# A change to a kernel

A Trainium2 kernel in raw Bass. Each change is traced through the code before it is run; then its result is given, and at the end why.

## The inputs

From the reference program:

~~~python
D_MODEL = 1024
BATCH = 1
SEQ = 512
DEPTH = 1
DEC_BATCH = 8
DEC_SEQ = 16
PAST_LEN = 512
CHUNK = 64
N_MEM = 256
EPS = 1e-6
GDN_HEADS = 4
GDN_DK = 128
GDN_DV = 128
GDN_CONV = 4
GDN_QK = GDN_HEADS * GDN_DK
GDN_V = GDN_HEADS * GDN_DV
GDN_CONV_DIM = 2 * GDN_QK + GDN_V
SC_DIM = 256
SC_GROUPS = 4
SC_CONV = 3
SB_HEADS = 4
SB_DH = 64
SB_W = SB_HEADS * SB_DH
SB_BLOCK = 128
D_MIX = GDN_V + SC_DIM + SB_W
IN_SIZES = (GDN_QK, GDN_QK, GDN_V, GDN_V, GDN_HEADS, GDN_HEADS,
            SC_DIM, SC_DIM, SC_DIM, SB_W, SB_W, SB_W)
D_IN = 2 * GDN_QK + 2 * GDN_V + 2 * GDN_HEADS + 3 * SC_DIM + 3 * SB_W
MEM_HEADS = 4
MEM_DH = 128
MEM_W = MEM_HEADS * MEM_DH
D_FF = 2816
FFN_CONV = 3
kernel_name = "hybrid_streaming_encoder_step"
F32 = jnp.float32
~~~

The reference program's inputs, by name, type and shape:

~~~text
x_prompt: float32 [1, 512, 1024]
x_sample: float32 [8, 16, 1024]
mem_prompt: float32 [1, 256, 1024]
state_gdn: float32 [1, 8, 4, 128, 128]
cache_gdn_conv: float32 [1, 8, 3, 1536]
cache_sc_conv: float32 [1, 8, 2, 256]
cache_sb_k: float32 [1, 8, 512, 4, 64]
cache_sb_v: float32 [1, 8, 512, 4, 64]
cache_mem_k: float32 [1, 8, 256, 4, 128]
cache_mem_v: float32 [1, 8, 256, 4, 128]
cache_ffn_conv: float32 [1, 8, 2, 2816]
norm_mix_g: float32 [1, 1024]
w_in: float32 [1, 1024, 3592]
gdn_conv_w: float32 [1, 4, 1536]
gdn_A_log: float32 [1, 4]
gdn_dt_bias: float32 [1, 4]
gdn_norm_g: float32 [1, 128]
sc_conv_w: float32 [1, 3, 256]
sc_norm_g: float32 [1, 256]
sb_norm_g: float32 [1, 256]
w_mix_out: float32 [1, 1024, 1024]
norm_mem_g: float32 [1, 1024]
mem_in_norm_g: float32 [1, 1024]
w_mq: float32 [1, 1024, 512]
w_mk: float32 [1, 1024, 512]
w_mv: float32 [1, 1024, 512]
mq_norm_g: float32 [1, 128]
mk_norm_g: float32 [1, 128]
w_mo: float32 [1, 512, 1024]
norm_ffn_g: float32 [1, 1024]
w_gate: float32 [1, 1024, 2816]
w_up: float32 [1, 1024, 2816]
ffn_conv_w: float32 [1, 3, 2816]
w_down: float32 [1, 2816, 1024]
~~~

## The kernel

This version passes the check below. Parts that the changes do not touch are left out, as marked.

~~~python
import concourse.bass as bass
from concourse import mybir
from contextlib import ExitStack
F32 = mybir.dt.float32
F32R = mybir.dt.float32r
ALU = mybir.AluOpType
ACT = mybir.ActivationFunctionType
AX = mybir.AxisListType
P = 128
D_MODEL, SEQ, DEC_BATCH, DEC_SEQ, PAST_LEN = 1024, 512, 8, 16, 512
KD = D_MODEL // P
TOK = SEQ + DEC_BATCH * DEC_SEQ
PT = SEQ // P
NT = TOK // P
HALF = TOK // 2
N_MEM, EPS = 256, 1e-6
HEADS, DK = 4, 128
GDN_DIM = 3 * HEADS * DK
SC_DIM, SB_W, SB_DH = 256, 256, 64
# ... lines 20 to 24 left out
CKCOL = SCOL + 3 * SC_DIM + SB_W
PAD = 3
NEG = -1.0e30
RING = 6
BLK = 2048
# ... lines 30 to 32 left out
X_PARTS = 4
# ... lines 34 to 42 left out
EARLY = 1152
ARENA = 16512
R0 = ARENA
R1 = R0 + NT * D_MODEL * 4
R2 = R1 + 2 * KD * TOK * 4
RF = R2 + 5 * BLK * 4
R3 = R2 + 6 * BLK * 4
CQ = R3 + 16 * TOK * 4
KT = CQ + 2 * TOK * 4
YB = KT + 2 * TOK * 4
TILE = 2048
DEEP = 3
FIRST = 3
R5 = R3 + FT * TOK * 4
def hybrid_step(nc, A, O):
    ctx = ExitStack()
    with ctx:
        at_r5 = [R5]
        def at(name, shape, offset, dt=F32):
            return nc.alloc_sbuf_tensor_at(name, shape, dt, offset=offset)
# ... lines 63 to 73 left out
        xres = at("xres", [P, NT, D_MODEL], R0)
        mhi = at("mhi", [P, KD, N_MEM], EARLY, F32R)
        memT = at("memT", [P, KD, N_MEM], RF)
        mlo = at("mlo", [P, KD, N_MEM], RF, F32R)
        scr = [at(f"scr{n}", [P, HEADS, P], R0 + 2048 * n) for n in range(10)]
        att_a = [at(f"att_a{n}", [P, 640], R0 + 5152 * n) for n in range(DEEP)]
        att_m = [at(f"att_m{n}", [P, 648], R0 + 5152 * n + 2560) for n in range(DEEP)]
        att_t = [t[:, 0:640] for t in att_m]
        hhi = at("hhi", [P, KD, TOK], R1, F32R)
        hlo = at("hlo", [P, KD, TOK], R1 + KD * TOK * 4, F32R)
        junk_mk = at("junk_mk", [P, HEADS, P], R3)
        SLOT = (EARLY, EARLY + 4096, EARLY + 8192, R0 + 5152 * DEEP, RF, RF + 4096,
                R3 + 12 * TOK * 4, R3 + 12 * TOK * 4 + 4096)
        kTs = [at(f"kTs{n}", [P, 2, 512], SLOT[(0, 1, 4, 5)[n % 4]]) for n in range(DEC_BATCH)]
        vraw = [at(f"vraw{n}", [P, 4, 256], SLOT[(2, 3, 6, 7)[n % 4]]) for n in range(DEC_BATCH)]
        qbl = at("qbl", [P, 2, DEC_BATCH, 32], EARLY + 12288)
        ovs = [at(f"ovs{n}", [P, P], EARLY + 14336 + 512 * n) for n in range(2)]
        XT = [at(f"XT{n}", [P, HEADS, P], EARLY + TILE * n) for n in range(NT)]
        qkD = [at(f"qkD{n}", [P, HEADS, P], EARLY + TILE * (NT + n) if n < 2 else RF + TILE * (n - 2)) for n in range(NT)]
        LT = [at(f"LT{n}", [P, HEADS, P], R5 + TILE * n) for n in range(NT)]
        BT = TILE // 2
        XTb = [at(f"XTb{n}", [P, HEADS, BLOCK], R0 + TILE * (1, 1, 3, 3, 5)[n] + BT * (n % 2)) for n in range(NT)]
        Xb = [at(f"Xb{n}", [P, HEADS, BLOCK], R0 + TILE * (7, 7, 9, 9, 5)[n] + BT * (n % 2 if n < PT else 1)) for n in range(NT)]
# ... lines 97 to 99 left out
        mkraw = [at(f"mkraw{n}", [P, 2, 512], R1 + 12288 + 4096 * n if n < 7 else EARLY) for n in range(DEC_BATCH)]
        kmT = [at(f"kmT{n}", [P, HEADS, N_MEM], EARLY + 4096 * n if n < 3 else R5 + 3328 + 4096 * (n - 3) if n < 5
# ... lines 102 to 108 left out
        mxhi = at("mxhi", [P, KD, TOK], R3 + 4 * TOK * 4, F32R)
        mxlo = at("mxlo", [P, KD, TOK], R1, F32R)
        sqA = [at(f"sqA{n}", [P, TOK], EARLY + 2560 * n) for n in range(2)]
        rA = [at(f"rA{n}", [P, TOK], EARLY + 5120 + 2560 * n) for n in range(2)]
        gT = at("gT", [8, TOK], YB)
        sqM = [at(f"sqM{n}", [P, TOK], R3 + 30720 + 2560 * n) for n in range(2)]
        rM = [at(f"rM{n}", [P, TOK], R3 + 35840 + 2560 * n) for n in range(2)]
        wraw = [at(f"wraw{n}", [P, BLK], R2 + BLK * 4 * n) for n in range(3)]
        wlo = [at(f"wlo{n}", [P, BLK], R2 + BLK * 4 * n, F32R) for n in range(3)]
        whi = [at(f"whi{n}", [P, BLK], R2 + BLK * 4 * (3 + n), F32R) for n in range(2)]
        qkvz = at("qkvz", [P, 16, TOK], R3)
        cq = at("cq", [P, 2, TOK], CQ)
# ... lines 121 to 129 stand in the diff
        gmem = at("gmem", [P, D_MODEL], R3 + 30720)
        xn2 = [at(f"xn2{n}", [P, D_MODEL], R3 + 34816 + 4096 * n) for n in range(2)]
        junk2 = at("junk2", [P, D_MODEL], R3 + 43008)
        gffn = at("gffn", [P, D_MODEL], R3 + 47104)
        probs = [at(f"probs{n}", [P, HEADS, N_MEM], R3 + 30720 + 4096 * n) for n in range(2)]
        probT = [at(f"probT{n}", [P, HEADS, 2, P], R3 + 38912 + 4096 * n) for n in range(2)]
        qz = [at(f"qz{n}", [P, HEADS, P], (EARLY + 12288, R5 + 11520)[n]) for n in range(2)]
        oms = at("oms", [P, HEADS, P], R3 + 30720)
        mkout = at("mkout", [P, 2, 512], R3 + 51200)
        pz = [at(f"pz{n}", [P, HEADS, 2, P], RF + 2 * TILE * n) for n in range(2)]
        act = at("act", [P, FT, TOK], R3)
        first_hi, first_lo = [at(f"first_{n}", [P, FIRST, TOK], EARLY + FIRST * TOK * 4 * i, F32R) for i, n in enumerate(("hi", "lo"))]
        ckv = keep("ckv", [P, NT, 512])
# ... lines 143 to 153 left out
        ident = keep("ident", [P, P])
        ones = keep("ones", [P, P])
# ... lines 156 to 165 left out
        w8hi = keep("w8hi", [P, KD, 8], F32R)
        w8lo = keep("w8lo", [P, KD, 8], F32R)
# ... lines 168 to 174 left out
        w8raw, cacheT, cacheS = lane("w8", KD, 8), lane("cacheT", 12, 24), lane("cacheS", 2, 16)
# ... lines 176 to 178 left out
        gains = keep("gains", [P, 2, KD])
# ... lines 180 to 191 left out
        flanes = at("flanes", [P, FT * 19], R5)
        fcw = flanes[:, 0:FT * 3].rearrange("p (a b) -> p a b", b=3)
        cacheF = flanes[:, FT * 3:FT * 19].rearrange("p (a b) -> p a b", b=16)
        fcst = at("fcst", [P, FT, 18], R5 + 1696)
        assert at_r5[0] <= 229344, at_r5[0]
        bank = [ctx.enter_context(nc.psum_tensor(f"bank{b}", [P, 512], F32)) for b in range(8)]
        bank_full = [sem(f"bank_full{b}") for b in range(8)]
# ... lines 199 to 205 stand in the diff
            "lt_ready", "xt0_ready", "xb_ready", "xt_zero", "lb_ready", "lm_ready", "kd_ready", *[f"vc_loaded{n}" for n in range(DEC_BATCH)],
            *[f"kc_loaded{n}" for n in range(DEC_BATCH)], "yb_ready", "apart_zero", "apart_ready", "A_ready", "q_blocks", "st_loaded", "vm_ready", "sqf_ready", "rf_ready", "y_ready",
            "yhi_ready", "ylo_ready", "xres_loaded", "gm_loaded", "f_loaded", "qsq_ready", "qr_ready", "qm_ready",
            "max_ready", "prob_ready", *[f"mc_loaded{n}" for n in range(DEC_BATCH)],
            *[f"mv_loaded{n}" for n in range(DEC_BATCH)], "om_hi", "qz_ready", "ffn_conv", "ffn_silu", "ahi_ready",
            "alo_ready", "out_sb", "out_mk", "out_mv", "out_rows", "out_frows", "out_pstate", "out_sstate",
            "out_y", "dve_chain", "act_chain", "pool_chain")}
# ... lines 213 to 220 left out
        def act_slots(n):
            j = n % (FIRST + KD)
            return (first_hi[:, j, :], first_lo[:, j, :]) if j < FIRST else (hhi[:, j - FIRST, :], hlo[:, j - FIRST, :])
# ... lines 224 to 237 left out
        rings = {"all": tuple(range(8)), "main": (0, 1, 2, 3, 4, 5), "long": (6, 7), "bulk": (0, 1, 2), "woven": (3, 4, 5), "few": (0, 1), "out": (0, 1, 2, 3, 4), "sums": (5, 6, 7), "tail": (5, 6, 7, 0, 1, 2, 3, 4), "gdn": (2, 3, 4, 5, 6, 7)}
# ... lines 239 to 242 left out
        def filled(eng, key):
            b, n = use[key]
            eng.wait_ge(bank_full[b], n)
            return b
        def evacuated(eng, key):
            b, n = use[key]
            eng.wait_ge(bank_free[b], n)
# ... lines 250 to 255 left out
        def lo_cut(eng, i):
            mine = sum(on_dve(j) == on_dve(i) for j in range(i + 1))
            eng.wait_ge(s["w_lo_dve" if on_dve(i) else "w_lo_ready"], mine)
# ... lines 259 to 265 left out
        def cols(w, c0, n=256):
            blocks.append((w[:, c0:c0 + n].rearrange("(k p) c -> p k c", p=P), KD, n))
# ... lines 268 to 271 left out
        B_CK = [rows(A["w_in"], k, 4, CKCOL) for k in (0, 4)]
# ... lines 273 to 285 left out
        def wv(t, i):
            _, nk, n = blocks[i]
            return t[i % len(t)][:, 0:nk * n].rearrange("p (k c) -> p k c", k=nk)
# ... lines 289 to 293 left out
        GN = (4, 5, 6, 7, 0, 1, 2, 3)
# ... lines 295 to 305 left out
        def _(pe):
            T = nc.tensor
            def take(key, long=False, at=None):
                at = "long" if long else at or ring[0]
                b = rings[at][ring_at[at] % len(rings[at])]
                ring_at[at] += 1
                turns[b] += 1
                use[key] = (b, turns[b])
                if turns[b] > 1:
                    pe.wait_ge(bank_free[b], turns[b] - 1)
                return b
            def done(ins, key):
                ins.then_inc(bank_full[use[key][0]], 1)
# ... lines 319 to 322 left out
            def across(name, i, hi, lo, cs=(0, 1)):
                lo_cut(pe, i)
                wh, wl = wv(whi, i), wv(wlo, i)
                for c in cs:
                    keys = [(name, c, h) for h in range(2)]
                    bs = [take(k) for k in keys]
# ... lines 329 to 370 left out
            def down(name, half, blks, left, tiles, ready=None, behind=lambda i: None):
                keys = [(name, half, t) for t in range(tiles)]
                bs = [take(k) for k in keys]
                nk = sum(blocks[i][1] for i in blks)
                k = 0
                for i in blks:
                    lo_cut(pe, i)
                    wh, wl = wv(whi, i), wv(wlo, i)
                    for kk in range(blocks[i][1]):
                        if ready:
                            ready(half, k)
                        hi, lo = left(half, k)
                        for t in range(tiles):
                            o = bank[bs[t]][:, :]
                            T.matmul(o, hi[:, t * P:(t + 1) * P], wh[:, kk, :], start=(k == 0), stop=False)
                            T.matmul(o, hi[:, t * P:(t + 1) * P], wl[:, kk, :], start=False, stop=False)
                            ins = T.matmul(o, lo[:, t * P:(t + 1) * P], wh[:, kk, :], start=False, stop=(k == nk - 1))
                            if k == nk - 1:
                                done(ins, keys[t])
                        if k < nk - 1:
                            step(ins, (name, half, k))
                        else:
                            ends[(name, half, k)] = ("bank", keys[-1])
                        k += 1
                    ends[i] = ends[(name, half, k - 1)]
                    behind(i)
            def rows_tiles(name, half, blks, left, ts):
                bs = [take((name, half, t)) for t in ts]
                k = 0
                nk = sum(blocks[i][1] for i in blks)
                for i in blks:
                    if ts[0] == 0:
                        lo_cut(pe, i)
                    wh, wl = wv(whi, i), wv(wlo, i)
                    for b, t in zip(bs, ts):
# ... lines 406 to 419 left out
            def turn_rows(kind, n, src, ready):
                pe.wait_ge(s["xn_ready"], ready)
                for g in range(2):
                    b = take((kind, n, g))
                    for j in range(4):
                        ins = T.transpose(bank[b][:, j * P:(j + 1) * P], src[:, (4 * g + j) * P:(4 * g + j + 1) * P],
                                          ident[:, :])
                    done(ins, (kind, n, g))
            def scores(n):
                kind, x, i = SB_ITEMS[n]
                if kind == "p":
# ... lines 431 to 435 left out
                    done(T.matmul(bank[b][:, i * P:w], ident[:, :], negm[:, :], start=False, stop=True), ("z", n, 0))
# ... lines 437 to 452 left out
            def turn_probs(n):
# ... lines 454 to 457 left out
                for g in range((nb + 3) // 4):
                    b = take(("AT", n, g))
                    for j in range(4 * g, min(nb, 4 * g + 4)):
                        ins = T.transpose(bank[b][:, (j % 4) * P:(j % 4 + 1) * P],
                                          att_a[n % DEEP][:, lo + j * P:lo + (j + 1) * P], ident[:, :])
                    done(ins, ("AT", n, g))
            oc = {}
            def values(n):
# ... lines 466 to 469 left out
                if kind == "p":
                    hp, h2 = divmod(x, 2)
                    if h2 == 0 and i == 0:
                        oc[hp] = take(("oc", hp), long=True)
                    for j in range(i + 1):
                        ins = T.matmul(bank[oc[hp]][64 * h2:64 * h2 + 64, i * P:(i + 1) * P],
                                       ckv[:, j, 256 + 64 * x:320 + 64 * x], a[:, j * P:(j + 1) * P],
# ... lines 477 to 486 left out
                for j in range(5):
                    for g in range(4):
                        b2, hp = divmod(g, 2)
                        v = vraw[2 * x + b2][:, j, hp * P:(hp + 1) * P] if j < 4 \
                            else ckv[:, PT, 256 + hp * P:256 + (hp + 1) * P]
# ... lines 492 to 494 left out
            def turn_values(n):
                x = SB_ITEMS[n][1]
                if x == 0:
                    oc[2] = take(("oc", 2), long=True)
                evacuated(pe, ("ov", n))
                ins = T.transpose(bank[oc[2]][:, x * P:(x + 1) * P], ovs[x % 2][:, :], ident[:, :])
                if x == 3:
                    done(ins, ("oc", 2))
# ... lines 503 to 520 stand in the diff
            for h in range(2):
                b = take(("gates", h))
                hs = slice(h * HALF, (h + 1) * HALF)
                for k in range(KD):
                    T.matmul(bank[b][0:8, 0:HALF], w8hi[:, k, :], hhi[:, k, hs], start=(k == 0), stop=False)
                    T.matmul(bank[b][0:8, 0:HALF], w8hi[:, k, :], hlo[:, k, hs], start=False, stop=False)
                    ins = T.matmul(bank[b][0:8, 0:HALF], w8lo[:, k, :], hhi[:, k, hs], start=False, stop=(k == KD - 1))
                done(ins, ("gates", h))
            def turn_gates():
# ... lines 530 to 532 left out
                for t in range(NT):
                    ins = T.transpose(bank[b][:, 8 * t:8 * t + 8], gT[0:8, t * P:(t + 1) * P], ident[0:8, 0:8])
                done(ins, ("gates", 2))
            def turn_keys():
                for t in range(NT):
                    evacuated(pe, ("ck", 0, t))
                for hp in range(2):
                    for g, ts in enumerate(((0, 1, 2, 3), (4,))):
                        b = take(("kT", hp, g))
                        for j, t in enumerate(ts):
                            ins = T.transpose(bank[b][:, j * P:(j + 1) * P], ckv[:, t, hp * P:(hp + 1) * P], ident[:, :])
                        done(ins, ("kT", hp, g))
            pe.wait_ge(s["consts"], 1)
# ... lines 546 to 566 left out
            def squares(c):
                pe.wait_ge(s["sq_ready"], c + 1)
                for h in range(2):
                    b = take(("l2", c, h))
                    done(T.matmul(bank[b][:, 0:HALF], ones[:, :], sqA[c % 2][:, h * HALF:(h + 1) * HALF],
# ... lines 572 to 578 left out
            def decay_rows(i):
                b = take(("gcol", i))
                T.matmul(bank[b][:, 0:4], (uptri if i < PT else up16)[:, :], gdec[:, i, :], start=True, stop=True)
                done(T.matmul(bank[b][:, 4:8], (ones if i < PT else same16)[:, :], gdec[:, i, :],
# ... lines 583 to 585 left out
                done(T.matmul(bank[b][:, :], ones[:, :], flat(rsrc[i % 2][0]), start=True, stop=True), ("grow", i))
            decay_rows(0)
            for i in range(NT):
# ... lines 589 to 606 left out
                done(T.matmul(bank[b][:, :], ones[:, :], flat(rsrc[i % 2][1]), start=True, stop=True), ("brow", i))
# ... lines 608 to 614 left out
            def turn_vk(i):
                tt = slice(i * P, (i + 1) * P)
                for name, f0 in (("Vt", 8), ("Kt", 4)):
                    b = take((name, i))
                    for h in range(HEADS):
                        ins = T.transpose(bank[b][:, h * P:(h + 1) * P], qkvz[:, f0 + h, tt], ident[:, :])
# ... lines 621 to 868 left out
            def turn_sample_values():
                evacuated(pe, ("oms", 0))
                b = take(("om", PT))
                for h in range(HEADS):
                    ins = T.transpose(bank[b][:, h * P:(h + 1) * P], oms[:, h, :], ident[:, :])
# ... lines 874 to 915 left out
            for j in range(1, FT // 2):
                across(("gate", j), B_GU[j][0], hhi, hlo)
                across(("up", j), B_GU[j][1], hhi, hlo)
# ... lines 919 to 922 left out
            down("dn", 0, B_DN[0], left_a, NT, ready_a)
            down("dn", 1, B_DN[1], left_a, NT, ready_a)
        @block.sync
        def _(sp):
            D = sp.dma_start
            def load_w(i):
                if i >= 3:
# ... lines 930 to 938 stand in the diff
            D(mrow[0][:, :], A["mem_prompt"][0:P, :]).then_inc(s["mrow_loaded"], 16)
            D(mrow[1][:, :], A["mem_prompt"][P:2 * P, :]).then_inc(s["mrow_loaded"], 16)
            def load_mem_k(bt):
                D(kmT[bt][:, :, :], A["cache_mem_k"][bt]).then_inc(s[f"mc_loaded{bt}"], 16)
            def load_k(bt):
                D(kTs[bt][:, :, :], A["cache_sb_k"][bt]).then_inc(s[f"kc_loaded{bt}"], 16)
            def load_v(bt):
                D(vraw[bt][:, :, :], A["cache_sb_v"][bt].rearrange("(j p) c -> p j c", p=P)).then_inc(s[f"vc_loaded{bt}"], 16)
            for i in range(3, B_OUT[0][0]):
                load_w(i)
                if i == B_SC:
                    filled(sp, ("rx", 1))
                    for bt in range(2):
                        load_k(bt)
                        load_v(bt)
                if i == B_SX:
                    for bt in range(2, 4):
                        load_k(bt)
                        load_v(bt)
                if i == B_QKV[3]:
                    for x in range(2):
                        filled(sp, ("z", N_S + x, 1))
                        for bt in (4 + 2 * x, 5 + 2 * x):
                            load_k(bt)
                if i == B_QKV[4]:
                    for x in range(2):
                        filled(sp, ("ov", N_S + x))
                        for bt in (4 + 2 * x, 5 + 2 * x):
                            load_v(bt)
                if i == B_QKV[1]:
                    for t in range(NT):
                        evacuated(sp, ("ck", 0, t))
                    for col, name in ((0, "sb_k"), (256, "sb_v")):
                        D(O["p_" + name].rearrange("(t p) c -> p t c", p=P), ckv[:, 0:PT, col:col + 256])\
                            .then_inc(s["out_sb"], 16)
                        D(O["s_" + name], ckv[:, PT, col:col + 256]).then_inc(s["out_sb"], 16)
# ... lines 975 to 977 left out
            for i in B_OUT[0]:
                load_w(i)
# ... lines 980 to 982 left out
            load_w(B_OUT[1][0])
# ... lines 984 to 995 left out
            load_w(B_OUT[1][1])
# ... lines 997 to 1001 left out
            for i in range(B_MK[0], B_MO[0][0] + 1):
                load_w(i)
# ... lines 1004 to 1014 left out
            load_w(B_MO[1][0])
# ... lines 1016 to 1027 left out
            for i in range(B_GU[0][0], B_DN[0][0] + 2):
                load_w(i)
            sp.wait_ge(s["ffn_conv"], FT)
            D(O["ffn_conv"], fcst[:, :, :]).then_inc(s["out_frows"], 16)
            for i in range(B_DN[0][0] + 2, NB):
                load_w(i)
# ... lines 1034 to 1043 left out
        def _(pool):
            G = nc.gpsimd
            chain = [0]
            def link(ins):
                chain[0] += 1
                ins.then_inc(s["pool_chain"], 1)
                pool.wait_ge(s["pool_chain"], chain[0])
            sel = G.affine_select
            upper, lower = half64(0), half64(1)
            G.memset(epsc[:, :], EPS).then_inc(s["eps_ready"], 1)
            G.memset(ones[:, :], 1.0).then_inc(s["ones_ready"], 1)
            link(G.memset(ident[:, :], 0.0))
            sel(out=ident[:, :], in_=ident[:, :], compare_op=ALU.not_equal, fill=1.0, base=0, pattern=[[-1, P]],
                channel_multiplier=1).then_inc(s["ident_ready"], 1)
            def cut_lo(i):
                pool.wait_ge(s["w_hi_ready"], i + 1)
                G.tensor_tensor(wv(wlo, i), wv(wraw, i), wv(whi, i).bitcast(F32), ALU.subtract)\
                    .then_inc(s["w_lo_ready"], 1)
# ... lines 1062 to 1075 left out
            link(sel(out=s16, in_=s16, compare_op=ALU.is_ge, fill=0.0, base=0, pattern=grid, channel_multiplier=1))
            link(sel(out=s16, in_=s16, compare_op=ALU.is_ge, fill=0.0, base=DEC_SEQ - 1,
                     pattern=[[DEC_SEQ, DEC_BATCH], [0, DEC_SEQ]], channel_multiplier=-1))
            s64 = same64[:, :].rearrange("p (a b) -> p a b", a=2)
            link(sel(out=s64, in_=s64, compare_op=ALU.is_ge, fill=0.0, base=0, pattern=[[-64, 2], [0, 64]],
                     channel_multiplier=1))
            link(sel(out=s64, in_=s64, compare_op=ALU.is_ge, fill=0.0, base=63, pattern=[[64, 2], [0, 64]],
# ... lines 1083 to 1085 left out
            G.tensor_copy(lmask[:, 0, :], ident[:, :])
# ... lines 1087 to 1092 left out
            link(ins)
            link(G.tensor_copy(up16[:, :], lmask[:, 4, :]))
            for l in range(LEVELS):
                up = lmask[:, l + 1, :] if l < LEVELS - 1 else uptri[:, :]
                link(G.tensor_tensor(lmask[:, l, :], up, lmask[:, l, :], ALU.subtract))
            link(G.tensor_copy(lmask[lower, 0:LEVELS - 1, upper], lmask[lower, 0:LEVELS - 1, lower]))
            link(G.tensor_copy(bident[upper, :], ident[upper, upper]))
            link(G.tensor_copy(bident[lower, :], ident[lower, lower]))
            link(G.tensor_tensor(newi[:, 0:P], same16[:, :], up16[:, :], ALU.subtract))
            for q in range(1, 8):
                link(G.tensor_tensor(newi[:, 0:16], newi[:, 0:16], newi[:, 16 * q:16 * q + 16], ALU.add))
            link(G.tensor_copy(newm[0:64, 96:112], newi[0:64, 0:16]))
            link(G.tensor_copy(newm[64:P, 112:128], newi[64:P, 0:16]))
            G.tensor_scalar(newi[:, :], newm[:, :], -1.0, 1.0, ALU.mult, ALU.add).then_inc(s["consts"], 1)
# ... lines 1107 to 1113 left out
            for i in range(NT):
# ... lines 1115 to 1117 left out
                link(G.tensor_tensor(XTb[i][:, :, :], LTb[i][:, :, :], spread(lmask[:, 0, upper], 1, [P, HEADS, BLOCK]), ALU.mult))
                G.tensor_tensor(XTb[i][:, :, :], spread(bident[:, :], 1, [P, HEADS, BLOCK]), XTb[i][:, :, :], ALU.subtract)\
# ... lines 1120 to 1132 left out
            for i in B_OUT[0]:
                cut_lo(i)
# ... lines 1135 to 1140 left out
            for n, f in enumerate(GN):
# ... lines 1142 to 1144 left out
                G.tensor_tensor(mxlo[:, f, :], mixed(f), mxhi[:, f, :].bitcast(F32), ALU.subtract)\
                    .then_inc(s["ylo_ready"], 1)
            for i in range(B_MK[1], B_GU[1][0]):
                if i != B_MQ[0]:
                    cut_lo(i)
        @block.scalar
        def _(act_e):
# ... lines 1152 to 1154 left out
            def link(ins):
                chain[0] += 1
                ins.then_inc(s["act_chain"], 1)
                e.wait_ge(s["act_chain"], chain[0])
            def cut_hi(i):
                e.wait_ge(w_loaded[i % 3], 16 * (i // 3 + 1))
                if i >= 2:
                    passed(e, i - 2)
                V(wv(whi, i), wv(wraw, i), ACT.Copy).then_inc(s["w_hi_ready"], 1)
            def rstd(col, n=1, width=D_MODEL, sem="rstd_ready"):
                link(V(stat[:, 1, col:col + n], stat[:, 0, col:col + n], ACT.Ln, bias=epsc[:, :], scale=1.0 / width))
                V(stat[:, 2, col:col + n], stat[:, 1, col:col + n], ACT.Exp, scale=-0.5).then_inc(s[sem], 1)
            def hi_part(kind, n, dst):
                for g in range(2):
                    b = filled(e, (kind, n, g))
                    V(dst[:, 4 * g:4 * g + 4], quad(b), ACT.Copy).then_inc(s["h_hi_ready"], 1)
# ... lines 1171 to 1179 stand in the diff
                ins.then_inc(bank_free[b], 1)
            evacuated(e, ("rx", 1))
            V(rx[:, :], rx[:, :], ACT.Exp, scale=-0.5).then_inc(s["rx_ready"], 1)
# ... lines 1183 to 1193 stand in the diff
            link(ins)
            rstd(0, 2, sem="mk_rstd")
            def gate(ct):
                e.wait_ge(s["conv_done"], ct + 3)
                V(cb[ct % 2][:, PAD:PAD + TOK], qkvz[:, ct, :], ACT.Sigmoid).then_inc(s["sig_ready"], 1)
            def conv_half(ct, key, h):
                t = cb[ct % 2]
                b = filled(e, key)
                if h == 0:
                    V(t[:, PAD:PAD + HALF], bank[b][:, 0:HALF], ACT.Copy).then_inc(bank_free[b], 1)
                    return
                V(t[:, PAD + HALF:PAD + SEQ], bank[b][:, 0:SEQ - HALF], ACT.Copy)
                V(conv_s(t)[:, :, PAD:], bank[b][:, SEQ - HALF:HALF].rearrange("p (b t) -> p b t", b=DEC_BATCH),
                  ACT.Copy).then_inc(bank_free[b], 1)
# ... lines 1208 to 1210 left out
            def l2(c):
                for h in range(2):
# ... lines 1213 to 1215 left out
                    ins = V(rA[c % 2][:, h * HALF:(h + 1) * HALF], bank[b][:, 0:HALF], ACT.Ln, bias=epsc[:, :])
                    ins.then_inc(bank_free[b], 1)
                evacuated(e, ("l2", c, 1))
                V(rA[c % 2][:, :], rA[c % 2][:, :], ACT.Exp, scale=-0.5).then_inc(s["rinv_ready"], 1)
            scale = SB_DH ** -0.5
            def sb_in(n):
# ... lines 1222 to 1229 left out
                for g, (c0, c1) in enumerate(((640 - w, 640),) if kind == "p" else ((0, 512), (512, 640))):
                    b = filled(e, ("z", n, g))
                    z = bank[b][:, 0:c1 - c0]
                    V(att_a[n % DEEP][:, c0:c1], z, ACT.Sigmoid, scale=scale)
                    V(att_m[n % DEEP][:, c0:c1], z, ACT.Sigmoid, scale=-scale).then_inc(bank_free[b], 1)
            def sb_turned(n):
                nb = SB_ITEMS[n][2] + 1 if SB_ITEMS[n][0] == "p" else 5
                for g in range(at_banks(n)):
                    b = filled(e, ("AT", n, g))
                    w = min(4, nb - 4 * g) * P
                    V(att_t[n % DEEP][:, 512 * g:512 * g + w], bank[b][:, 0:w], ACT.Copy).then_inc(bank_free[b], 1)
            def to_sbuf_half(dst, key, h):
                b = filled(e, key)
                V(dst[:, h * HALF:(h + 1) * HALF], bank[b][:, 0:HALF], ACT.Copy).then_inc(bank_free[b], 1)
# ... lines 1244 to 1252 stand in the diff
            def keys_out():
                for hp in range(2):
                    for g, (c0, w) in enumerate(((0, SEQ), (SEQ, P))):
                        b = filled(e, ("kT", hp, g))
                        V(kT[:, hp, c0:c0 + w], bank[b][:, 0:w], ACT.Copy).then_inc(bank_free[b], 1)
            def to_yc(hp):
                b = filled(e, ("oc", hp))
                V(yc[:, hp, 0:SEQ], bank[b][:, :], ACT.Copy).then_inc(bank_free[b], 1)
            def samples_to_yc():
                b = filled(e, ("oc", 2))
                for h2 in range(2):
                    r = slice(64 * h2, 64 * h2 + 64)
                    for hp in range(2):
                        src = bank[b][r, :].rearrange("p (b a q t) -> p b a q t", b=DEC_BATCH, a=2, q=2)[:, :, hp, h2, :]
                        ins = V(yc[r, hp, SEQ:TOK].rearrange("p (b t) -> p b t", b=DEC_BATCH), src, ACT.Copy)
                ins.then_inc(bank_free[b], 1)
            def values_out(n):
# ... lines 1270 to 1273 left out
                V(ovs[x % 2][:, :], bank[b][:, 0:P], ACT.Copy).then_inc(bank_free[b], 1)
            for u, (name, i, c, h) in enumerate(UNITS):
                if c == 0 and h == 0:
                    cut_hi(i + 1)
# ... lines 1278 to 1306 left out
            def row_sources(i):
                if i >= 2:
                    filled(e, ("brow", i - 2))
                for h in range(HEADS):
                    ins = V(rsrc[i % 2][0][:, h, :], tri(i)[:, :], ACT.Copy, scale=gdec[:, i, h:h + 1])
                ins.then_inc(s["rhs_ready"], 1)
                for h in range(HEADS):
                    ins = V(rsrc[i % 2][1][:, h, :], ident[:, :], ACT.Copy, scale=beta[:, i, h:h + 1])
# ... lines 1315 to 1319 left out
            for c in range(8):
                l2(c)
                if c == 3:
                    cut_hi(B_Z[1])
# ... lines 1324 to 1329 left out
                if c == 1:
                    evacuated(e, ("gates", 2))
                    e.wait_ge(s["gates_act"], 1)
                    V(gtmp[:, 0], gba[:, :, 0:4], ACT.Exp, scale=-1.0)
                    link(V(gtmp[:, 1], gtmp[:, 3], ACT.Abs))
                    link(V(gtmp[:, 1], gtmp[:, 1], ACT.Exp, scale=-1.0))
                    V(gtmp[:, 1], gtmp[:, 1], ACT.Ln, bias=ones[:, 0:1])
                    V(nA[:, :], alog[:, :], ACT.Exp).then_inc(s["gates_act"], 1)
            cut_hi(B_SB)
            def blocks_out(i):
                e.wait_ge(s["lt_ready"], i + 1)
                for g in range(2):
                    ins = V(LTb[i][half64(g), :, :], LT[i][half64(g), :, half64(g)], ACT.Copy)
# ... lines 1343 to 1364 left out
            for l in range(1, LEVELS - 1):
                for i in TILES_AT[l]:
                    b = filled(e, ("Y", l, i))
                    V(Xb[i][:, :, :], packed(b), ACT.Copy).then_inc(bank_free[b], 1)
# ... lines 1369 to 1371 left out
            for i in range(PT):
                b = filled(e, ("X", LEVELS - 2, i))
                V(Xb[i][upper, :, :], packed(b)[upper, :, :], ACT.Copy).then_inc(bank_free[b], 1)
            for i in range(PT):
                b = filled(e, ("Y", LEVELS - 1, i))
                V(Xb[i][lower, :, :], packed(b)[lower, :, :], ACT.Copy, scale=-1.0).then_inc(bank_free[b], 1)
# ... lines 1378 to 1389 left out
            def vn_part(i):
                b = filled(e, ("vn", i))
                V((smp_vn if i == PT else scr[8 + i % 2])[:, :, :], quad(b), ACT.Copy).then_inc(bank_free[b], 1)
            def o_part(i):
                b = filled(e, ("o", i) if i < PT else ("oT", 0))
                V(qkvz[:, 0:HEADS, i * P:(i + 1) * P], quad(b), ACT.Copy).then_inc(bank_free[b], 1)
            def group_rms(n):
                if n >= 2:
                    e.wait_ge(s["y_ready"], n - 1)
                for h in range(2):
                    b = filled(e, ("gn", n, h))
                    V(rG[n % 2][:, h * HALF:(h + 1) * HALF], bank[b][:, 0:HALF], ACT.Ln, bias=epsc[:, :],
                      scale=1.0 / (DK if GN[n] < 4 else SB_DH)).then_inc(bank_free[b], 1)
                evacuated(e, ("gn", n, 1))
                V(rG[n % 2][:, :], rG[n % 2][:, :], ACT.Exp, scale=-0.5).then_inc(s["rf_ready"], 1)
            def y_hi(n):
                e.wait_ge(s["y_ready"], n + 1)
                V(mxhi[:, GN[n], :], mixed(GN[n]), ACT.Copy).then_inc(s["yhi_ready"], 1)
# ... lines 1408 to 1410 left out
            for i in range(PT):
# ... lines 1412 to 1418 left out
                elif i == 1:
                    b = filled(e, ("o", PT))
                    V(smp_o[:, :, :], quad(b), ACT.Copy).then_inc(bank_free[b], 1)
# ... lines 1422 to 1469 left out
            for t in range(2):
                b = filled(e, ("memkT", t))
                V(memkT[:, :, t * P:(t + 1) * P], quad(b), ACT.Copy).then_inc(bank_free[b], 1)
            for h in range(HEADS):
# ... lines 1474 to 1480 left out
                V(rM[h % 2][:, :], rM[h % 2][:, :], ACT.Exp, scale=-0.5).then_inc(s["qr_ready"], 1)
# ... lines 1482 to 1501 left out
            def om_part(i):
                b = filled(e, ("om", i))
                V(omhi[:, :, i * P:(i + 1) * P], quad(b), ACT.Copy).then_inc(s["om_hi"], 1)
            def sample_probs_turned():
                e.wait_ge(s["pz_ready"], 1)
                for g in range(2):
                    b = filled(e, ("pT", PT, g))
                    for n in range(2):
                        ins = V(apart(pz[n][:, 2 * g:2 * g + 2, :, :].rearrange("p h n t -> p (h n) t"), n), apart(quad(b), n), ACT.Copy)
                    ins.then_inc(bank_free[b], 1)
            soft(0)
            for i in range(NT):
                if i + 1 < NT:
                    soft(i + 1)
                if i == 0:
                    for t in range(2):
                        b = filled(e, ("mv", 0, t))
                        V(memv[:, t, :], bank[b][:, :], ACT.Copy, scale=stat[:, 2, t:t + 1]).then_inc(bank_free[b], 1)
                    cut_hi(B_MO[1][0])
# ... lines 1521 to 1529 left out
            V(oms[:, :, :], quad(b), ACT.Copy).then_inc(bank_free[b], 1)
# ... lines 1531 to 1536 left out
            cut_hi(26)
            square_rows(4, 12, "mo", junk3)
            cut_hi(27)
            norm_hi("norm3", 3)
            def act_hi(n):
                half, k = divmod(n, FT)
                if n >= FIRST + KD:
                    passed(e, ("dn",) + divmod(n - FIRST - KD, FT))
# ... lines 1545 to 1548 left out
                V(act_slots(n)[0], act[:, k, :], ACT.Copy).then_inc(s["ahi_ready"], 1)
            for j in range(FT // 2):
# ... lines 1551 to 1565 left out
                cut_hi(28 + 2 * j)
# ... lines 1567 to 1570 left out
                cut_hi(29 + 2 * j)
            nxt = B_DN[0][0] + 2
            for n in range(FIRST, 2 * FT):
                act_hi(n)
                if n % 4 == 3 and n >= KD and nxt < NB:
                    cut_hi(nxt)
                    nxt += 1
            while nxt < NB:
                cut_hi(nxt)
                nxt += 1
        @block.vector
        def _(dve):
            V = nc.vector
            chain = [0]
            def link(ins):
                chain[0] += 1
                ins.then_inc(s["dve_chain"], 1)
                dve.wait_ge(s["dve_chain"], chain[0])
            def cut_lo(i):
                dve.wait_ge(s["w_hi_ready"], i + 1)
                V.tensor_tensor(wv(wlo, i), wv(wraw, i), wv(whi, i).bitcast(F32), ALU.subtract)\
                    .then_inc(s["w_lo_dve"], 1)
            for t in cb:
                V.memset(t[:, 0:PAD], 0.0)
            def lo_part(kind, n, hi, lo):
                for g in range(2):
                    lo_part.count += 1
                    dve.wait_ge(s["h_hi_ready"], lo_part.count)
                    b, _ = use[(kind, n, g)]
                    V.tensor_tensor(lo[:, 4 * g:4 * g + 4], quad(b), hi[:, 4 * g:4 * g + 4].bitcast(F32), ALU.subtract)\
                        .then_inc(bank_free[b], 1)
            lo_part.count = 0
            def hidden(k):
                V.scalar_tensor_tensor(out=xT[:, k, :], in0=xT[:, k, :], scalar=gains[:, 0, k:k + 1], in1=rx[:, :],
                                       op0=ALU.mult, op1=ALU.mult).then_inc(s["hf_ready"], 1)
# ... lines 1606 to 1635 stand in the diff
                                    cq[r, :, SEQ:TOK].rearrange("p a (b t) -> p a b t", b=DEC_BATCH))
            ins.then_inc(s["q_blocks"], 1)
            cut_lo(B_SC)
            for h in range(2):
                b = filled(dve, ("gates", h))
                V.tensor_copy(gT[:, h * HALF:(h + 1) * HALF], bank[b][0:8, 0:HALF]).then_inc(bank_free[b], 1)
            def conv(t, out, w, taps, state, npads):
                first = PAD + 1 - taps
# ... lines 1644 to 1648 left out
                for k in range(taps):
                    a, bb = t[:, first + k:first + k + SEQ], ts[:, :, first + k:first + k + DEC_SEQ]
# ... lines 1651 to 1653 left out
                    else:
                        V.scalar_tensor_tensor(out=out[:, 0:SEQ], in0=a, scalar=w[:, k:k + 1], in1=out[:, 0:SEQ],
                                               op0=ALU.mult, op1=ALU.add)
                        ins = V.scalar_tensor_tensor(out=os, in0=bb, scalar=w[:, k:k + 1], in1=os,
                                                     op0=ALU.mult, op1=ALU.add)
                    if k < taps - 1:
                        link(ins)
                return ins
            def pads(t, cache, n):
                link(V.tensor_copy(conv_s(t)[:, :, PAD - n:PAD], cache.rearrange("p (b t) -> p b t", b=DEC_BATCH)))
# ... lines 1664 to 1686 left out
            def short_conv(c):
# ... lines 1688 to 1693 left out
                V.tensor_tensor(t[:, PAD:PAD + HALF], bank[b][:, 0:HALF], scC[:, c, 0:HALF], ALU.mult)\
                    .then_inc(bank_free[b], 1)
                b = filled(dve, keys[1])
                V.tensor_tensor(t[:, PAD + HALF:PAD + SEQ], bank[b][:, 0:SEQ - HALF], scC[:, c, HALF:SEQ], ALU.mult)
                V.tensor_tensor(conv_s(t)[:, :, PAD:], bank[b][:, SEQ - HALF:HALF].rearrange("p (b t) -> p b t", b=DEC_BATCH),
# ... lines 1699 to 1703 left out
            def gate_yb(c, h):
                b = filled(dve, ("sB", c, h))
                hs = slice(h * HALF, (h + 1) * HALF)
                V.tensor_tensor(yb[:, c, hs], yb[:, c, hs], bank[b][:, 0:HALF], ALU.mult).then_inc(bank_free[b], 1)
            def weights(n):
# ... lines 1709 to 1712 left out
                a, m = att_a[n % DEEP], att_m[n % DEEP]
                if kind == "s":
                    c = 96 - 32 * x
                    V.tensor_tensor(a[:, 512:640], a[:, 512:640], newm[:, c:c + P], ALU.mult)
                    link(V.tensor_tensor(m[:, 512:640], m[:, 512:640], newi[:, c:c + P], ALU.max))
                mr = m[:, 640 - w:640][:, ::-1]
                link(V.tensor_tensor_scan(mr, mr, ones[:, 0:1].to_broadcast([P, w]), 1.0, ALU.mult, ALU.mult))
                V.tensor_tensor(a[:, 640 - w:640], a[:, 640 - w:640], m[:, 641 - w:641], ALU.mult)\
                    .then_inc(s["A_ready"], 1)
            def beta_decay():
                evacuated(dve, ("gates", 2))
                V.tensor_tensor(gtmp[:, 3], gba[:, :, 4:8], spread(dtb[:, :], 1, [P, NT, HEADS]), ALU.add)\
                    .then_inc(s["gates_act"], 1)
                dve.wait_ge(s["gates_act"], 2)
                link(V.tensor_scalar(gtmp[:, 0], gtmp[:, 0], 1.0, None, ALU.add))
                V.reciprocal(beta[:, :, :], gtmp[:, 0])
                link(V.tensor_scalar(gtmp[:, 2], gtmp[:, 3], 0.0, None, ALU.max))
                link(V.tensor_tensor(gtmp[:, 2], gtmp[:, 2], gtmp[:, 1], ALU.add))
# ... lines 1731 to 1763 left out
            def decay_part(i):
# ... lines 1765 to 1767 left out
                V.tensor_tensor(gcs[:, i, 2, :], gcs[:, i, 1, :], gcs[:, i, 0, :], ALU.subtract).then_inc(s["dif_ready"], 1)
# ... lines 1769 to 1819 left out
            for l in range(1, LEVELS - 1):
                if l == 1:
                    gate_yb(1, 0)
                for i in TILES_AT[l]:
                    b = filled(dve, ("dX", l, i))
                    if l < last_level(i):
                        V.tensor_tensor(XTb[i][:, :, :], XTb[i][:, :, :], packed(b), ALU.subtract).then_inc(bank_free[b], 1)
# ... lines 1827 to 1898 left out
            def add_res(name, half, t):
                b = filled(dve, (name, half, t))
                c = slice(512 * half, 512 * half + 512)
                V.tensor_tensor(xres[:, t, c], xres[:, t, c], bank[b][:, :], ALU.add).then_inc(bank_free[b], 1)
# ... lines 1903 to 1976 left out
            def om_part(i):
# ... lines 1978 to 1980 left out
                V.tensor_tensor(omlo[:, :, c], quad(b), omhi[:, :, c].bitcast(F32), ALU.subtract).then_inc(bank_free[b], 1)
# ... lines 1982 to 2023 left out
            def act_lo(n):
# ... lines 2025 to 2027 left out
                V.tensor_tensor(lo, act[:, k, :], hi.bitcast(F32), ALU.subtract).then_inc(s["alo_ready"], 1)
            for j in range(FT // 2):
# ... lines 2030 to 2040 left out
                for c in range(2):
                    ct = 2 * j + c
                    dve.wait_ge(s["ffn_silu"], ct + 1)
                    for h in range(2):
                        b = filled(dve, (("up", j), c, h))
                        hs = slice(h * HALF, (h + 1) * HALF)
                        V.tensor_tensor(act[:, ct, hs], act[:, ct, hs], bank[b][:, 0:HALF], ALU.mult).then_inc(bank_free[b], 1)
# ... lines 2048 to 2072 left out
def _layout(np, inputs):
# ... lines 2074 to 2079 left out
    gains = np.stack([by_lane(i["norm_mix_g"], 1), by_lane(i["mem_in_norm_g"], 1)], axis=1)
# ... lines 2081 to 2095 left out
def kernel(**inputs):
# ... lines 2097 to 2103 left out
    for name, a in given.items():
        arrays[f"in_{name}"] = _np.ascontiguousarray(a)
        A[name] = nc.dram_tensor(f"in_{name}", a.shape, F32, kind="ExternalInput").ap()
# ... lines 2107 to 2111 left out
    for name, first in (("gdn_conv", 3), ("sc_conv", 2), ("ffn_conv", 2)):
# ... lines 2113 to 2116 left out
~~~

## The check

Each version is built for the chip and then run in the instruction-level simulator with its race detector on. The run must end, and the outputs must be finite and agree with the reference within bounds. A version can fail by a data race, a semaphore race, a deadlock, NaN or inf, wrong values, a read of memory that it has not written, or a refusal by the build. The simulator fills memory that was never written with NaN and refuses most reads of bytes that still belong to an earlier tile. The race detector takes semaphore waits and drains, with what follows from them, as order. Queue order serves between TensorE's matmuls and transposes, except in the row-tile case below; on another engine it does not order a compute instruction's write after an earlier compute instruction's read, whatever the distance. It also counts as data races, when nothing orders them, two engines on one PSUM bank and 32-partition quadrant, reads included; two matmuls from different row tiles of one tiling mode into one bank and quadrant; and two Pool instructions in which different Q7 cores both read or both write the same 16 partitions, the cores being counted from each operand's start partition. A wait on an engine's compute instruction covers its earlier compute instructions. Most reads of SBUF or PSUM bytes last written under another tensor's name are refused, padding included.

## Change 1, to the kernel above

~~~diff
--- before.py
+++ after.py
@@ -121,9 +121,13 @@
         yb = at("yb", [P, 2, TOK], YB)
         kT = at("kT", [P, 2, TOK], KT)
         xT = at("xT", [P, KD, TOK], R3)
-        sqx = at("sqx", [P, KD, TOK], R3 + KD * TOK * 4)
+        sqx = [at(f"sqx{n}", [P, 2, TOK], EARLY + 5120 * n) for n in range(3)]
+        xhi = at("xhi", [P, KD, TOK], R0, F32R)
+        xlo = at("xlo", [P, KD, TOK], R3 + KD * TOK * 4, F32R)
+        SQX = (0, 1, 2, 1)
         mrow = [at(f"mrow{n}", [P, D_MODEL], CQ + 4096 * n) for n in range(2)]
         rx = at("rx", [P, TOK], YB)
+        rcol = at("rcol", [P, NT], YB + TOK * 4)
         qm = at("qm", [P, HEADS, TOK], R3)
         omhi = at("omhi", [P, HEADS, TOK], R3 + 10240, F32R)
         omlo = at("omlo", [P, HEADS, TOK], R3 + 20480, F32R)
@@ -199,7 +203,7 @@
         bank_free = [sem(f"bank_free{b}") for b in range(8)]
         w_loaded = [sem(f"w_loaded{n}") for n in range(3)]
         s = {n: sem(n) for n in (
-            "eps_ready", "ident_ready", "consts", "small_loaded", "gains_loaded", *[f"x_loaded{n}" for n in range(X_PARTS)], "ones_ready", "sqx_ready", "sqs_ready", "rx_ready",
+            "eps_ready", "ident_ready", "consts", "small_loaded", "gains_loaded", *[f"x_loaded{n}" for n in range(X_PARTS)], "ones_ready", "xhi_ready", "xlo_ready", "sqx_ready", "sqs_ready", "rx_ready",
             "hf_ready", "hhi_ready", "hlo_ready", "mrow_loaded", "memT_loaded", "mem_hi", "mem_lo", "mk_rstd", "pz_ready", "rstd_ready", "xn_ready", "h_hi_ready",
             "w_hi_ready", "w_lo_ready", "w_lo_dve", "w8_ready", "kstep", "conv_done", "sig_ready", "silu_done", "sq_ready", "rinv_ready",
             "l2_done", "gates", "gates_act", "rhs_ready", "dif_ready", "dt_ready", "dtu_ready", "small_exp",
@@ -503,18 +507,24 @@
                     ends[("av", n)] = ("bank", ("oc", 2))
                 else:
                     step(ins, ("av", n))
-            pe.wait_ge(s["ones_ready"], 1)
-            bs = [take(("rx", h)) for h in range(2)]
-            for p in range(X_PARTS):
-                pe.wait_ge(s["sqs_ready"], p + 1)
-                for h in range(2):
-                    ins = T.matmul(bank[bs[h]][:, 0:HALF], ones[:, :], sqx[:, 2 * p, h * HALF:(h + 1) * HALF],
-                                   start=(p == 0), stop=(p == X_PARTS - 1))
-                    if p == X_PARTS - 1:
-                        done(ins, ("rx", h))
-            def ready_h(h, k):
-                pe.wait_ge(s["hlo_ready"], k + 1)
-            down("ck", 0, B_CK, lambda h, k: (hhi[:, k, :], hlo[:, k, :]), NT, ready_h)
+            def ready_x(h, k):
+                if k == 2:
+                    pe.wait_ge(s["ones_ready"], 1)
+                    pe.wait_ge(s["sqs_ready"], X_PARTS)
+                    for g in range(2):
+                        b = take(("rx", g), long=True)
+                        done(T.matmul(bank[b][:, 0:HALF], ones[:, :], sqx[0][:, 0, g * HALF:(g + 1) * HALF],
+                                      start=True, stop=True), ("rx", g))
+                if k == 6:
+                    pe.wait_ge(s["ident_ready"], 1)
+                    pe.wait_ge(s["rx_ready"], 1)
+                    b = take(("rcol", 0), long=True)
+                    for t in range(NT):
+                        ins = T.transpose(bank[b][:, 8 * t:8 * t + 8], rx[0:8, t * P:(t + 1) * P], ident[0:8, 0:8])
+                    done(ins, ("rcol", 0))
+                pe.wait_ge(s["xlo_ready"], k + 1)
+            down("ck", 0, B_CK, lambda h, k: (xhi[:, k, :], xlo[:, k, :]), NT, ready_x)
+            pe.wait_ge(s["hlo_ready"], KD)
             pe.wait_ge(s["ident_ready"], 1)
             across(("cq", 0), B_CQ, hhi, hlo)
             pe.wait_ge(s["w8_ready"], 2)
@@ -930,9 +940,9 @@
                     passed(sp, i - 3)
                 D(wv(wraw, i), blocks[i][0]).then_inc(w_loaded[i % 3], 16)
             D(gains[:, :, :], A["gains"]).then_inc(s["gains_loaded"], 16)
+            load_w(0)
             for p in range(X_PARTS):
                 D(xT[:, 2 * p:2 * p + 2, :], A["xT"][:, 2 * p:2 * p + 2, :]).then_inc(s[f"x_loaded{p}"], 16)
-            load_w(0)
             load_w(1)
             D(lanes[:, :], A["lanes"]).then_inc(s["small_loaded"], 16)
             load_w(2)
@@ -1171,9 +1181,17 @@
             LN_EXP = "natural_log_exp_and_others"
             e.preload_act_table_set(LN_EXP)
             e.wait_ge(s["eps_ready"], 1)
+            e.wait_ge(w_loaded[0], 16)
+            V(whi[0][:, BLK // 2:BLK], wraw[0][:, BLK // 2:BLK], ACT.Copy).then_inc(s["w_hi_ready"], 1)
+            e.wait_ge(s["gains_loaded"], 16)
             for p in range(X_PARTS):
                 e.wait_ge(s[f"x_loaded{p}"], 16)
-                V(sqx[:, 2 * p:2 * p + 2, :], xT[:, 2 * p:2 * p + 2, :], ACT.Square).then_inc(s["sqx_ready"], 1)
+                for k in (2 * p, 2 * p + 1):
+                    V(xhi[:, k, :], xT[:, k, :], ACT.Copy, scale=gains[:, 0, k:k + 1]).then_inc(s["xhi_ready"], 1)
+                if p == 3:
+                    e.wait_ge(s["sqs_ready"], 2)
+                V(sqx[SQX[p]][:, :, :], xT[:, 2 * p:2 * p + 2, :], ACT.Square).then_inc(s["sqx_ready"], 1)
+            cut_hi(1)
             for h in range(2):
                 b = filled(e, ("rx", h))
                 ins = V(rx[:, h * HALF:(h + 1) * HALF], bank[b][:, 0:HALF], ACT.Ln, bias=epsc[:, :], scale=1.0 / D_MODEL)
@@ -1183,11 +1201,10 @@
             for k in range(KD):
                 e.wait_ge(s["hf_ready"], k + 1)
                 V(hhi[:, k, :], xT[:, k, :], ACT.Copy).then_inc(s["hhi_ready"], 1)
-                if k == 1:
-                    cut_hi(1)
+                if k == 3:
+                    cut_hi(2)
             e.wait_ge(s["small_loaded"], 16)
             V(w8hi[:, :, :], w8raw[:, :, :], ACT.Copy).then_inc(s["w8_ready"], 1)
-            cut_hi(2)
             e.wait_ge(s["mrow_loaded"], 32)
             for n in range(2):
                 ins = V(mrow[n][:, :], mrow[n][:, :], ACT.Square, accum_out=stat[:, 0, n:n + 1])
@@ -1244,9 +1261,11 @@
             def to_sbuf(dst, keys):
                 for h in range(2):
                     to_sbuf_half(dst, keys[h], h)
+            b = filled(e, ("rcol", 0))
+            link(V(rcol[:, :], bank[b][:, 0:8 * NT].rearrange("p (t e) -> p t e", e=8)[:, :, 0], ACT.Copy))
             for t in range(NT):
                 b = filled(e, ("ck", 0, t))
-                V(ckv[:, t, :], bank[b][:, :], ACT.Copy).then_inc(bank_free[b], 1)
+                V(ckv[:, t, :], bank[b][:, :], ACT.Copy, scale=rcol[:, t:t + 1]).then_inc(bank_free[b], 1)
             cut_hi(B_SC)
             for c in range(2):
                 to_sbuf(cq[:, c, :], [(("cq", 0), c, h) for h in range(2)])
@@ -1606,30 +1625,54 @@
             def hidden_lo(k):
                 dve.wait_ge(s["hhi_ready"], k + 1)
                 V.tensor_tensor(hlo[:, k, :], xT[:, k, :], hhi[:, k, :].bitcast(F32), ALU.subtract).then_inc(s["hlo_ready"], 1)
-            for p in range(X_PARTS):
+            def token_lo(k):
+                dve.wait_ge(s["xhi_ready"], k + 1)
+                V.scalar_tensor_tensor(out=xlo[:, k, :], in0=xT[:, k, :], scalar=gains[:, 0, k:k + 1],
+                                       in1=xhi[:, k, :].bitcast(F32), op0=ALU.mult, op1=ALU.subtract).then_inc(s["xlo_ready"], 1)
+            def square_sum(p):
                 dve.wait_ge(s["sqx_ready"], p + 1)
-                V.tensor_tensor(sqx[:, 2 * p, :], sqx[:, 2 * p, :], sqx[:, 2 * p + 1, :], ALU.add).then_inc(s["sqs_ready"], 1)
+                t = sqx[SQX[p]]
+                ins = V.tensor_tensor(t[:, 0, :], t[:, 0, :], t[:, 1, :], ALU.add)
+                if p > 0:
+                    link(ins)
+                    dve.wait_ge(s["sqs_ready"], p)
+                    ins = V.tensor_tensor(sqx[0][:, 0, :], sqx[0][:, 0, :], t[:, 0, :], ALU.add)
+                ins.then_inc(s["sqs_ready"], 1)
+            first = BLK // 2
             dve.wait_ge(w_loaded[0], 16)
-            V.tensor_copy(wv(whi, 0), wv(wraw, 0)).then_inc(s["w_hi_ready"], 1)
+            link(V.tensor_copy(whi[0][:, 0:first], wraw[0][:, 0:first]))
+            V.tensor_tensor(wlo[0][:, 0:first], wraw[0][:, 0:first], whi[0][:, 0:first].bitcast(F32), ALU.subtract)
+            dve.wait_ge(s["w_hi_ready"], 1)
+            V.tensor_tensor(wlo[0][:, first:BLK], wraw[0][:, first:BLK], whi[0][:, first:BLK].bitcast(F32), ALU.subtract)\
+                .then_inc(s["w_lo_dve"], 1)
             dve.wait_ge(s["gains_loaded"], 16)
+            token_lo(0)
+            token_lo(1)
+            square_sum(0)
+            token_lo(2)
+            square_sum(1)
+            square_sum(2)
+            token_lo(3)
+            square_sum(3)
+            token_lo(4)
+            cut_lo(1)
+            for k in range(5, KD):
+                token_lo(k)
             dve.wait_ge(s["rx_ready"], 1)
             hidden(0)
-            cut_lo(0)
             for k in range(KD):
                 if k > 0:
                     hidden_lo(k - 1)
                 if k + 1 < KD:
                     hidden(k + 1)
-                if k == 3:
-                    cut_lo(1)
             hidden_lo(KD - 1)
             cut_lo(B_CQ)
             link(V.memset(qbl[:, :, :, :], 0.0))
-            for t in att_m:
-                V.memset(t[:, 640:641], 1.0)
             for c in range(2):
                 for h in range(2):
                     evacuated(dve, (("cq", 0), c, h))
+            for t in att_m:
+                V.memset(t[:, 640:641], 1.0)
             for h2 in range(2):
                 r = slice(64 * h2, 64 * h2 + 64)
                 ins = V.tensor_copy(qbl[r, :, :, 16 * h2:16 * h2 + 16],
~~~

### Trace

1. The diff in order.
   - Buffers: `sqx` becomes three [P,2,TOK] tiles at EARLY. `xhi` is new at R0, `xlo` at R3+KD*TOK*4, `rcol` at YB+TOK*4.
   - Semaphores: `xhi_ready` and `xlo_ready` are added.
   - PE: the `rx` sums move into `ready_x` at k=2 on ring "long". An `rcol` transpose is taken there at k=6. The `ck` product reads `xhi`/`xlo`.
   - SP: `load_w(0)` moves ahead of the xT loads.
   - ACT: it makes half of `whi[0]`, `xhi`, the squares and `cut_hi(1)`. `cut_hi(2)` moves to k=3. `rcol` is evacuated and scales `ckv`.
   - DVE: `token_lo`, `square_sum` and a split cut of block 0 are added. The `att_m` memset moves behind the `cq` evacuations.

2. Addresses. TOK=640 and NT=5, so R0=16512, R1=16512+20480=36992, R2=77952, RF=118912, R3=127104, CQ=168064, YB=178304.
   - `sqx` covers 1152..16512 and ends exactly at R0.
   - `xhi` covers 16512..36992 and ends exactly at R1.
   - `xlo` covers 147584..168064 and ends at CQ, so it misses xT (127104..147584) and `mrow`.
   - `rcol` covers 180864..180884, behind `rx` (178304..180864). No new tile overlaps another new tile.

3. Block 0 cut. DVE writes columns 0..1023 of `whi[0]`, linked, then cuts them into `wlo[0]`. ACT writes columns 1024..2047 and raises `w_hi_ready` to 1. DVE waits for that, cuts the rest and raises `w_lo_dve`. PE's `lo_cut` covers both DVE cuts, and through the wait ACT's half. This closes.

4. Squares. SQX=(0,1,2,1).
   - For p=3, ACT rewrites `sqx[1]` after `sqs_ready` >= 2, which is the add that read it in `square_sum(1)`.
   - In `square_sum`, `dve.wait_ge(s["sqs_ready"], p)` orders the running sum in `sqx[0]`, and `link(ins)` orders the pair add.
   - PE waits for four. DVE's feeds (`xhi_ready`, `sqx_ready`) come from ACT in compatible order, and `sqs_ready` 2 needs only `token_lo(0..2)` and two squares. No cycle.

5. Can `hidden(k)` overwrite xT[k] while an earlier DVE `token_lo(k)` reads it? Queue order does not count.
   - For k=0..3, `square_sum(3)` follows those reads and feeds `rx_ready`.
   - For k=4, `hidden_lo(2)` precedes `hidden(4)` and waits `hhi_ready` >= 3. ACT raised that after `hf_ready` 3, an increment of `hidden(2)`, issued after every `token_lo`. A wait covers the engine's earlier instructions, so the reads are done. k=7 goes the same way. ACT's reads of xT precede its `rx_ready`. This closes.

6. Operands. The `scalar_tensor_tensor` in `token_lo` has in0=xT and in1=xhi in SBUF, both starting at partition 0, with a [P,1] scalar. ACT takes `gains[:, 0, k:k + 1]` as a pointer scale, after `gains_loaded`. The Trainium skill's ScalarE page allows scale as a [128,1] pointer operand, and `rcol[:, t:t + 1]` is the same form. The `rcol` transposes read rx[0:8] against ident[0:8,0:8]. Every partition of `rx` holds the same token sum, so column 0 of each 8-wide group is the right rstd. Arithmetic is sound: gain before the product, rstd per row after it.

7. Who else uses the bytes of `xhi`? `att_a`/`att_m` lie at R0+5152n, up to 31968. The `att_m` memset now waits for `cq`, which PE issues after `ck`, so that neighbour closes. The next slot does not look covered: `SLOT[3]` is R0+5152*DEEP = 31968, and `vraw[1]` takes `SLOT[(2, 3, 6, 7)[1]]`, 4096 bytes, 31968..36064. Relative to R0 that is 15456..19552. `xhi[:, 6]` covers 15360..17920 and `xhi[:, 7]` covers 17920..20480. Both are hit.

8. When is `vraw[1]` loaded? In SP's loop, at `i == B_SC`, after `load_w(B_SC)` and `filled(sp, ("rx", 1))`.
   - The index: blocks 0 and 1 are B_CK, cut next is B_CQ=2, and ACT's next cut is `cut_hi(B_SC)`, so B_SC=3 by the running count in `w_hi_ready`.
   - `load_w(3)` does `passed(sp, 0)`, the end of block 0, the `step` at k=3.
   - `filled(sp, ("rx", 1))` is now met by the matmul at k=2, inside `down`.
   - Neither wait reaches k=6 or k=7 of block 1, where PE reads `xhi[:, 6]` and `xhi[:, 7]`. In the old code nothing in this phase read those bytes, since the product used `hhi` at R1.

9. Could another wait order them? The SP path to `load_v(1)` is `load_w(3)`, the filled wait, `load_k(0)`, `load_v(0)`, `load_k(1)`, with no further wait printed. In the other direction, PE at k=6 waits `ident_ready`, `rx_ready` and `xlo_ready` 7, none raised by the load. ACT's writes of `xhi` do precede the load, through `sqx_ready` 4 and `sqs_ready` 4, but PE's reads are unordered with it. Each fp32-wide k step issues 15 matmuls of 512 columns, so the load has ample time to land before k=7. This is a data race between an SP DMA write and TensorE reads.

10. The other early loads: `kTs[0]` and `kTs[1]` cover 1152..9344, and `vraw[0]` covers 9344..13440, over `sqx`. The last `sqx` reader is the `rx` matmul. ACT and DVE uses precede `sqs_ready` 4, and `filled(("rx", 1))` covers both matmuls. This closes.

11. Banks. "long" is (6, 7): `rx` 0 takes bank 6, `rx` 1 takes bank 7, and `rcol` takes bank 6 as turn 2 after `bank_free[6]` >= 1, which the Ln increment supplies. The evacuation is `link(V(rcol[:, :], ...))`, and `link` increments only `act_chain`. `bank_free[6]` is never raised for turn 2. The third taker of bank 6 waits for `bank_free[6]` >= 2. On ring "long", `("oc", 0)` gets bank 7 and `("oc", 2)` gets bank 6, if nothing on another ring takes it sooner. The count stays at 1, so PE stops: a certain hang.

12. Weighing. Two faults stand: the load of `vraw[1]` over `xhi` during block 1 of `ck`, and the missing free of bank 6. The race is between accesses inside the `ck` product and no schedule orders them. The hang needs a third taker of bank 6, which comes only after `ck`. The race is therefore forecast to be met first, with the deadlock as the alternative.

Verdict before the run: it fails with a data race (chance of passing: 3 in 100).

### Result

The version failed with a data race.

~~~text
RaceCondition: Single-core race (core 0)
WRITE(vraw1_81) without proper synchronization with prior op READ(xhi_186) which is DVE instruction #20, but this WRITE is only synchronized with DVE instructions through #16. The current op is SDMA packets on HWDGE queue of SP (qSPDynamicHW) engines 0,1,2,3,4,5,6,7,8,9,10,11,12,13,14,15 (#15 on engine 0).
Prior Instruction I-9165 : DVE TensorScalarPtr wait:S[xhi_ready]>=7 out=[dt.float32r@xlo_187_set+3840:[[5120, 128], [1, 640]]] in=[dt.float32@xT_182_set+3840:[[5120, 128], [1, 640]], dt.float32@gains_249_set+6:[[16, 128], [1, 1]], dt.float32@xhi_186_set+3840:[[5120, 128], [1, 640]]] op0=AluOpType.mult reverse0=False op1=AluOpType.subtract reverse1=False apply_transpose=False is_tensor_scalar_addr=False is_scalar_tensor_tensor=True is_tensor_tensor_scan=False negate_second_output=False  update:S[xlo_ready]++1
Current Instruction I-7191 :  SP DMACopy out=[dt.float32@vraw1_81_set:[[1024, 128], [256, 4], [1, 256]]] in=[dt.float32@in_cache_sb_v_set+131072:[[256, 128], [32768, 4], [1, 256]]] queue=qSPDynamicHW mode=Copy oob_is_err=True cce_op=AluOpType.bypass single_packet=False ant_dge_precooked=True  update:S[vc_loaded1]+=16
~~~

## Trying a fix

Steps 7 to 9 found this overlap. WRITE(vraw1) is `load_v(1)`; the READ(xhi), offset 3840 with `xhi_ready` >= 7, is DVE's `token_lo(6)`, a reader besides PE. `("rx", 1)` no longer covers either, so SP must wait for `ck`'s end. Step 11's missing bank free also needs repair.

~~~diff
--- before.py
+++ after.py
@@ -958,5 +958,5 @@
                 load_w(i)
                 if i == B_SC:
-                    filled(sp, ("rx", 1))
+                    filled(sp, ("ck", 0, NT - 1))
                     for bt in range(2):
                         load_k(bt)
@@ -1263,5 +1263,6 @@
                     to_sbuf_half(dst, keys[h], h)
             b = filled(e, ("rcol", 0))
-            link(V(rcol[:, :], bank[b][:, 0:8 * NT].rearrange("p (t e) -> p t e", e=8)[:, :, 0], ACT.Copy))
+            V(rcol[:, :], bank[b][:, 0:8 * NT].rearrange("p (t e) -> p t e", e=8)[:, :, 0], ACT.Copy).then_inc(bank_free[b], 1)
+            evacuated(e, ("rcol", 0))
             for t in range(NT):
                 b = filled(e, ("ck", 0, t))
~~~

The last `ck` matmul follows PE's wait for `xlo_ready` 8, so its bank count covers every PE and DVE read of `xhi`. Blocks 0 and 1 are already requested, so SP's wait closes no cycle. The ACT copy now frees bank 6, and `evacuated` keeps `rcol` ordered before its use as scale. The shifted turns of rings "long" and "main" are the main risk, since many later takes are left out. Chance of passing: 80 in 100.

The patched version passed the check.

The run confirms that no race or deadlock remains in the simulator; the patched version was not run on a chip. The SP wait cures the race, but adds more order than needed: `kTs[0]`, `vraw[0]` and `kTs[1]` miss `xhi`, so three loads give up their overlap with the rest of `ck`. The `bank_free` hunk was never run alone, so its need rests on the code.

## Why change 1 failed

The deciding rule, from the check and the message, is that only semaphore waits and drains order a DMA write after another engine's read. In the passing kernel, `vraw[1]` sat on the same bytes, but that phase's product read `hhi` at R1 = 36992, above the slot's end at 36064. The Trainium skill's architecture page calls unsynced concurrent access to the same memory a real hazard, so a chip could get wrong values (not run).

The trace in hindsight. The forecast was right. Steps 7 and 8 decided it: the overlap, and the `rx` wait that stops short of k=6.

The pair that the detector reported has DVE's `token_lo(6)` as its reader, while step 9 names TensorE reads, which are unordered as well by the code. Its "ample time to land" is a timing guess.

Step 8's B_SC=3 rests on left-out block definitions. The patched version's wait names `ck` itself and does not depend on that number.

Step 11's missing `bank_free[6]` increment stands in the code. The patched version adds `.then_inc(bank_free[b], 1)` and so lacks that fault. The hang itself was not run.

To carry over. When a new buffer takes bytes that a later DMA load also uses, check that the load's wait covers the buffer's last reads and writes on every engine, not only an intermediate result made from the same input.
